# Interleaving the RG-LRU convolution, gates and scans with the input projection: ordering of the vector engine's steps

A Trainium2 kernel in raw Bass, reviewed for correctness before it was run.

## The reference

~~~python
import math
import jax, jax.numpy as jnp
from jax import lax
import numpy as np
D_MODEL = 1024
BATCH = 1
SEQ = 128
DEPTH = 2
DEC_BATCH = 1
DEC_SEQ = 512
PAST_LEN = 256
GRID_W = 64
HEAD_DIM = 64
W_A = D_MODEL // 4
W_B = D_MODEL // 2
W_C = D_MODEL - W_A - W_B
H_A = W_A // HEAD_DIM
HD_A = HEAD_DIM
RWKV_DECAY_LORA = 64
RWKV_ICLR_LORA = 64
RWKV_GATE_LORA = 128
DECAY_SCALE = 0.606531
H_B = W_B // HEAD_DIM
DV = HEAD_DIM
DK = HEAD_DIM // 2
ROPE_PAIRS = DK // 4
ROPE_BASE = 10000.0
Q_BLOCK = 128
LRU_BW = HEAD_DIM
LRU_BLOCKS = W_C // LRU_BW
CONV_W = 4
CONV_LEFT = 2
LRU_C = 8.0
PEER_HEADS = 8
PEER_N_KEYS = 128
PEER_TOPK = 16
PEER_DQ = 256
N_EXPERTS = PEER_N_KEYS ** 2
PEER_BLOCK = 128
D_IN = 3 * W_A + 3 * W_B + 2 * W_C
SPLIT_POINTS = (W_A, 2 * W_A, 3 * W_A, 3 * W_A + W_B, 3 * W_A + 2 * W_B, 3 * W_A + 3 * W_B, 3 * W_A + 3 * W_B + W_C)
RMS_EPS = 1e-6
GN_EPS = 64e-5
kernel_name = 'hybrid_diffusion_rwkv7_diffattn_rglru_peer_step'
def rmsnorm(x, g, eps=RMS_EPS):
    xf = x.astype(jnp.float32)
    y = xf * lax.rsqrt(jnp.mean(xf * xf, axis=-1, keepdims=True) + eps)
    return (y * g.astype(jnp.float32)).astype(x.dtype)
def head_layernorm(x, g, eps=GN_EPS):
    xf = x.astype(jnp.float32)
    mu = jnp.mean(xf, axis=-1, keepdims=True)
    var = jnp.mean(jnp.square(xf - mu), axis=-1, keepdims=True)
    return ((xf - mu) * lax.rsqrt(var + eps) * g.astype(jnp.float32)).astype(x.dtype)
def l2_normalize(x):
    xf = x.astype(jnp.float32)
    return (xf * lax.rsqrt(jnp.maximum(jnp.sum(xf * xf, axis=-1, keepdims=True), 1e-12))).astype(x.dtype)
def adaln_params(cond, w, b):
    m = jax.nn.silu(cond) @ w + b
    return jnp.split(m[:, None, :], 6, axis=-1)
def axial_rope_tables(T):
    rows = T // GRID_W
    row = jnp.repeat(jnp.arange(rows), GRID_W).astype(jnp.float32)
    col = jnp.tile(jnp.arange(GRID_W), rows).astype(jnp.float32)
    inv = ROPE_BASE ** (-jnp.arange(ROPE_PAIRS, dtype=jnp.float32) / ROPE_PAIRS)
    ang = jnp.concatenate([row[:, None] * inv, col[:, None] * inv], axis=-1)
    return jnp.cos(ang), jnp.sin(ang)
def apply_axial_rope(x, cos, sin):
    x1 = x[..., 0::2]
    x2 = x[..., 1::2]
    c = cos[None, :, None, None, :].astype(x.dtype)
    s = sin[None, :, None, None, :].astype(x.dtype)
    return jnp.stack([x1 * c - x2 * s, x1 * s + x2 * c], axis=-1).reshape(x.shape)
def blocked_diff_attention(q, k, v, lam):
    B, H, Sq = q.shape[:3]
    nb = Sq // Q_BLOCK
    qb = jnp.moveaxis(q.reshape(B, H, nb, Q_BLOCK, 2, DK), 2, 0)
    scale = DK ** -0.5
    def one_block(qi):
        s = jnp.einsum('bhqcd,bhkcd->bhcqk', qi, k).astype(jnp.float32) * scale
        p = jax.nn.softmax(s, axis=-1)
        p = p[:, :, 0] - lam * p[:, :, 1]
        return jnp.einsum('bhqk,bhkd->bhqd', p.astype(v.dtype), v)
    o = lax.map(one_block, qb)
    return jnp.moveaxis(o, 0, 2).reshape(B, H, Sq, DV)
def rwkv7_scan(r, w, k, v, kk, a, s0, reverse):
    xs = (jnp.swapaxes(r, 0, 1), jnp.swapaxes(w, 0, 1), jnp.swapaxes(k, 0, 1),
          jnp.swapaxes(v, 0, 1), jnp.swapaxes(kk, 0, 1), jnp.swapaxes(a, 0, 1))
    def step(S, inp):
        r_t, w_t, k_t, v_t, kk_t, a_t = inp
        sa = jnp.einsum('bhij,bhj->bhi', S, -kk_t)
        S = (S * w_t[:, :, None, :] + sa[..., None] * (kk_t * a_t)[:, :, None, :]
             + v_t[..., None] * k_t[:, :, None, :])
        return S, jnp.einsum('bhij,bhj->bhi', S, r_t)
    s_last, o = lax.scan(step, s0, xs, reverse=reverse)
    return jnp.swapaxes(o, 0, 1), s_last
def rwkv7_mixer(h, r, k, v, lp, s0):
    B, T, _ = h.shape
    shp = (B, T, H_A, HD_A)
    rh = r.reshape(shp)
    kh = k.reshape(shp)
    vh = v.reshape(shp)
    kk = l2_normalize((k * lp['rwkv_kk']).reshape(shp))
    o_sum = None
    states = []
    for d in range(2):
        w = jnp.exp(-DECAY_SCALE * jax.nn.sigmoid(lp['rwkv_w0'][d] + jnp.tanh(h @ lp['rwkv_wA'][d]) @ lp['rwkv_wB'][d]))
        a = jax.nn.sigmoid(lp['rwkv_a0'][d] + (h @ lp['rwkv_aA'][d]) @ lp['rwkv_aB'][d])
        kd = k * (1.0 + (a - 1.0) * lp['rwkv_ka'])
        o, s_last = rwkv7_scan(rh, w.reshape(shp), kd.reshape(shp), vh, kk, a.reshape(shp), s0[:, d], reverse=(d == 1))
        o_sum = o if o_sum is None else o_sum + o
        states.append(s_last)
    o = head_layernorm(o_sum, lp['rwkv_ln_g'].reshape(H_A, HD_A))
    bonus = jnp.sum(rh * kh * lp['rwkv_rk'], axis=-1, keepdims=True) * vh
    g = jax.nn.sigmoid(h @ lp['rwkv_gA']) @ lp['rwkv_gB']
    out = (o + bonus).reshape(B, T, W_A) * g
    return out, jnp.stack(states, axis=1)
def diff_attention_mixer(q, k, v, lp, lam_init, rope, ctx_k, ctx_v):
    B, T, _ = q.shape
    qh = q.reshape(B, T, H_B, 2, DK)
    kh = k.reshape(B, T, H_B, 2, DK)
    vh = v.reshape(B, T, H_B, DV)
    if rope is not None:
        cos, sin = rope
        qh = apply_axial_rope(qh, cos, sin)
        kh = apply_axial_rope(kh, cos, sin)
    k_new = jnp.transpose(kh.reshape(B, T, H_B, 2 * DK), (0, 2, 1, 3))
    v_new = jnp.transpose(vh, (0, 2, 1, 3))
    if ctx_k is None:
        k_all, v_all = k_new, v_new
    else:
        k_all = jnp.concatenate([ctx_k, k_new], axis=2)
        v_all = jnp.concatenate([ctx_v, v_new], axis=2)
    Sk = k_all.shape[2]
    f32 = jnp.float32
    lam = (jnp.exp(jnp.sum(lp['diff_lq1'].astype(f32) * lp['diff_lk1'].astype(f32)))
           - jnp.exp(jnp.sum(lp['diff_lq2'].astype(f32) * lp['diff_lk2'].astype(f32))) + lam_init)
    o = blocked_diff_attention(jnp.transpose(qh, (0, 2, 1, 3, 4)), k_all.reshape(B, H_B, Sk, 2, DK), v_all, lam)
    o = rmsnorm(o, lp['diff_subln_g'], eps=1e-5) * (1.0 - lam_init)
    out = jnp.transpose(o, (0, 2, 1, 3)).reshape(B, T, W_B)
    return out, k_new, v_new
def centred_depthwise_conv(x, w, b):
    T = x.shape[1]
    xp = jnp.pad(x, ((0, 0), (CONV_LEFT, CONV_W - 1 - CONV_LEFT), (0, 0)))
    y = b
    for j in range(CONV_W):
        y = y + xp[:, j:j + T] * w[j]
    return y
def linear_scan(a, b, h0, reverse):
    def step(h, ab):
        h = ab[0] * h + ab[1]
        return h, h
    h_last, hs = lax.scan(step, h0, (jnp.swapaxes(a, 0, 1), jnp.swapaxes(b, 0, 1)), reverse=reverse)
    return jnp.swapaxes(hs, 0, 1), h_last
def rglru_mixer(xc, gc, lp, s0):
    B, T, _ = xc.shape
    xconv = centred_depthwise_conv(xc, lp['lru_conv_w'], lp['lru_conv_b'])
    xg = xconv.reshape(B, T, LRU_BLOCKS, LRU_BW)
    h_sum = None
    states = []
    for d in range(2):
        gate_r = jax.nn.sigmoid(jnp.einsum('btgi,gij->btgj', xg, lp['lru_wa'][d]).reshape(B, T, W_C) + lp['lru_ba'][d])
        gate_i = jax.nn.sigmoid(jnp.einsum('btgi,gij->btgj', xg, lp['lru_wx'][d]).reshape(B, T, W_C) + lp['lru_bx'][d])
        log_a = -LRU_C * gate_r.astype(jnp.float32) * jax.nn.softplus(-lp['lru_lambda'][d].astype(jnp.float32))
        a = jnp.exp(log_a).astype(xc.dtype)
        bterm = (jnp.sqrt(-jnp.expm1(2.0 * log_a)) * (gate_i * xconv).astype(jnp.float32)).astype(xc.dtype)
        hs, h_last = linear_scan(a, bterm, s0[:, d], reverse=(d == 1))
        h_sum = hs if h_sum is None else h_sum + hs
        states.append(h_last)
    y = h_sum * jax.nn.gelu(gc, approximate=False)
    return y, jnp.stack(states, axis=1)
def token_mixers(h, lp, lam_init, rope, ctx_k, ctx_v, s_rwkv0, s_lru0):
    proj = h @ lp['w_in']
    r_a, k_a, v_a, q_b, k_b, v_b, x_c, g_c = jnp.split(proj, SPLIT_POINTS, axis=-1)
    out_a, s_rwkv = rwkv7_mixer(h, r_a, k_a, v_a, lp, s_rwkv0)
    out_b, k_new, v_new = diff_attention_mixer(q_b, k_b, v_b, lp, lam_init, rope, ctx_k, ctx_v)
    out_c, s_lru = rglru_mixer(x_c, g_c, lp, s_lru0)
    y = jnp.concatenate([out_a, out_b, out_c], axis=-1) @ lp['w_out']
    return y, k_new, v_new, s_rwkv, s_lru
def peer_ffn(h, wq, sub_keys, u_tab, v_tab):
    B, T, D = h.shape
    n = B * T
    x = h.reshape(n, D)
    q = (x @ wq).reshape(n, PEER_HEADS, 2, PEER_DQ // 2)
    s = jnp.einsum('nhcd,hckd->nhck', q, sub_keys).astype(jnp.float32)
    s1, i1 = lax.top_k(s[:, :, 0], PEER_TOPK)
    s2, i2 = lax.top_k(s[:, :, 1], PEER_TOPK)
    cand = (s1[..., :, None] + s2[..., None, :]).reshape(n, PEER_HEADS, PEER_TOPK * PEER_TOPK)
    cidx = (i1[..., :, None] * PEER_N_KEYS + i2[..., None, :]).reshape(n, PEER_HEADS, PEER_TOPK * PEER_TOPK)
    top, pos = lax.top_k(cand, PEER_TOPK)
    idx = jnp.take_along_axis(cidx, pos, axis=-1)
    gate = jax.nn.softmax(top, axis=-1).astype(h.dtype)
    nb = n // PEER_BLOCK
    def one_block(args):
        xb, ib, gb = args
        act = jax.nn.gelu(jnp.einsum('nd,nhkd->nhk', xb, u_tab[ib]), approximate=False)
        return jnp.einsum('nhk,nhkd->nd', gb * act, v_tab[ib])
    y = lax.map(one_block, (x.reshape(nb, PEER_BLOCK, D),
                            idx.reshape(nb, PEER_BLOCK, PEER_HEADS, PEER_TOPK),
                            gate.reshape(nb, PEER_BLOCK, PEER_HEADS, PEER_TOPK)))
    return y.reshape(B, T, D)
def trunk_layer(x, mod, lp, lam_init, rope, ctx_k, ctx_v, s_rwkv0, s_lru0):
    sh1, sc1, g1, sh2, sc2, g2 = mod
    h = rmsnorm(x, lp['norm1_g']) * (1.0 + sc1) + sh1
    y, k_new, v_new, s_rwkv, s_lru = token_mixers(h, lp, lam_init, rope, ctx_k, ctx_v, s_rwkv0, s_lru0)
    x = x + g1 * y
    h2 = rmsnorm(x, lp['norm2_g']) * (1.0 + sc2) + sh2
    x = x + g2 * peer_ffn(h2, lp['peer_wq'], lp['peer_keys'], lp['peer_u'], lp['peer_v'])
    return x, k_new, v_new, s_rwkv, s_lru
def setup_inputs(seed: int = 0) -> dict:
    key = jax.random.key(seed)
    ks = iter(jax.random.split(key, 64))
    f32 = jnp.float32
    def nrm(shape, scale):
        return jax.random.normal(next(ks), shape, f32) * scale
    def gain(shape):
        return 1.0 + nrm(shape, 0.02)
    u_lam = jax.random.uniform(next(ks), (DEPTH, 2, W_C), f32, 0.9, 0.999)
    p_lam = u_lam ** (1.0 / LRU_C)
    lru_lambda = jnp.log(p_lam) - jnp.log1p(-p_lam)
    return {
        'x_prompt': nrm((BATCH, SEQ, D_MODEL), 1.0),
        'x_sample': nrm((DEC_BATCH, DEC_SEQ, D_MODEL), 1.0),
        'c': nrm((DEC_BATCH, D_MODEL), 1.0),
        'cache_k': nrm((DEC_BATCH, DEPTH, H_B, PAST_LEN, 2 * DK), 1.0),
        'cache_v': nrm((DEC_BATCH, DEPTH, H_B, PAST_LEN, DV), 1.0),
        'state_rwkv': nrm((DEC_BATCH, DEPTH, 2, H_A, HD_A, HD_A), 0.3),
        'state_lru': nrm((DEC_BATCH, DEPTH, 2, W_C), 0.5),
        'c_ctx': nrm((D_MODEL,), 1.0),
        'mod_w': nrm((DEPTH, D_MODEL, 6 * D_MODEL), 0.5 * D_MODEL ** -0.5),
        'mod_b': nrm((DEPTH, 6 * D_MODEL), 0.02),
        'norm1_g': gain((DEPTH, D_MODEL)),
        'norm2_g': gain((DEPTH, D_MODEL)),
        'w_in': nrm((DEPTH, D_MODEL, D_IN), D_MODEL ** -0.5),
        'w_out': nrm((DEPTH, W_A + W_B + W_C, D_MODEL), (W_A + W_B + W_C) ** -0.5),
        'rwkv_w0': nrm((DEPTH, 2, W_A), 0.5),
        'rwkv_wA': nrm((DEPTH, 2, D_MODEL, RWKV_DECAY_LORA), D_MODEL ** -0.5),
        'rwkv_wB': nrm((DEPTH, 2, RWKV_DECAY_LORA, W_A), 0.5 * RWKV_DECAY_LORA ** -0.5),
        'rwkv_a0': nrm((DEPTH, 2, W_A), 0.5),
        'rwkv_aA': nrm((DEPTH, 2, D_MODEL, RWKV_ICLR_LORA), D_MODEL ** -0.5),
        'rwkv_aB': nrm((DEPTH, 2, RWKV_ICLR_LORA, W_A), 0.5 * RWKV_ICLR_LORA ** -0.5),
        'rwkv_gA': nrm((DEPTH, D_MODEL, RWKV_GATE_LORA), D_MODEL ** -0.5),
        'rwkv_gB': nrm((DEPTH, RWKV_GATE_LORA, W_A), RWKV_GATE_LORA ** -0.5),
        'rwkv_kk': 0.85 + nrm((DEPTH, W_A), 0.05),
        'rwkv_ka': 1.0 + nrm((DEPTH, W_A), 0.05),
        'rwkv_rk': nrm((DEPTH, H_A, HD_A), 0.1),
        'rwkv_ln_g': gain((DEPTH, W_A)),
        'diff_lq1': nrm((DEPTH, DK), 0.1),
        'diff_lk1': nrm((DEPTH, DK), 0.1),
        'diff_lq2': nrm((DEPTH, DK), 0.1),
        'diff_lk2': nrm((DEPTH, DK), 0.1),
        'diff_subln_g': gain((DEPTH, DV)),
        'lru_conv_w': nrm((DEPTH, CONV_W, W_C), 0.5),
        'lru_conv_b': nrm((DEPTH, W_C), 0.02),
        'lru_wa': nrm((DEPTH, 2, LRU_BLOCKS, LRU_BW, LRU_BW), LRU_BW ** -0.5),
        'lru_ba': nrm((DEPTH, 2, W_C), 0.02),
        'lru_wx': nrm((DEPTH, 2, LRU_BLOCKS, LRU_BW, LRU_BW), LRU_BW ** -0.5),
        'lru_bx': nrm((DEPTH, 2, W_C), 0.02),
        'lru_lambda': lru_lambda,
        'peer_wq': nrm((DEPTH, D_MODEL, PEER_HEADS * PEER_DQ), D_MODEL ** -0.5),
        'peer_keys': nrm((DEPTH, PEER_HEADS, 2, PEER_N_KEYS, PEER_DQ // 2), (PEER_DQ // 2) ** -0.5),
        'peer_u': nrm((DEPTH, N_EXPERTS, D_MODEL), D_MODEL ** -0.5),
        'peer_v': nrm((DEPTH, N_EXPERTS, D_MODEL), 0.25),
        'final_norm_g': gain((D_MODEL,)),
    }
def reference(x_prompt, x_sample, c, cache_k, cache_v, state_rwkv, state_lru, c_ctx,
              mod_w, mod_b, norm1_g, norm2_g, w_in, w_out,
              rwkv_w0, rwkv_wA, rwkv_wB, rwkv_a0, rwkv_aA, rwkv_aB, rwkv_gA, rwkv_gB,
              rwkv_kk, rwkv_ka, rwkv_rk, rwkv_ln_g,
              diff_lq1, diff_lk1, diff_lq2, diff_lk2, diff_subln_g,
              lru_conv_w, lru_conv_b, lru_wa, lru_ba, lru_wx, lru_bx, lru_lambda,
              peer_wq, peer_keys, peer_u, peer_v, final_norm_g):
    Bp = x_prompt.shape[0]
    Ts = x_sample.shape[1]
    rope = axial_rope_tables(Ts)
    zero_rwkv = jnp.zeros((Bp, 2, H_A, HD_A, HD_A), x_prompt.dtype)
    zero_lru = jnp.zeros((Bp, 2, W_C), x_prompt.dtype)
    xp = x_prompt
    xs = x_sample
    ks_list, vs_list, sr_list, sl_list = [], [], [], []
    for l in range(DEPTH):
        lp = {
            'w_in': w_in[l], 'w_out': w_out[l], 'norm1_g': norm1_g[l], 'norm2_g': norm2_g[l],
            'rwkv_w0': rwkv_w0[l], 'rwkv_wA': rwkv_wA[l], 'rwkv_wB': rwkv_wB[l],
            'rwkv_a0': rwkv_a0[l], 'rwkv_aA': rwkv_aA[l], 'rwkv_aB': rwkv_aB[l],
            'rwkv_gA': rwkv_gA[l], 'rwkv_gB': rwkv_gB[l], 'rwkv_kk': rwkv_kk[l], 'rwkv_ka': rwkv_ka[l],
            'rwkv_rk': rwkv_rk[l], 'rwkv_ln_g': rwkv_ln_g[l],
            'diff_lq1': diff_lq1[l], 'diff_lk1': diff_lk1[l], 'diff_lq2': diff_lq2[l], 'diff_lk2': diff_lk2[l],
            'diff_subln_g': diff_subln_g[l],
            'lru_conv_w': lru_conv_w[l], 'lru_conv_b': lru_conv_b[l], 'lru_wa': lru_wa[l], 'lru_ba': lru_ba[l],
            'lru_wx': lru_wx[l], 'lru_bx': lru_bx[l], 'lru_lambda': lru_lambda[l],
            'peer_wq': peer_wq[l], 'peer_keys': peer_keys[l], 'peer_u': peer_u[l], 'peer_v': peer_v[l],
        }
        lam_init = 0.8 - 0.6 * math.exp(-0.3 * l)
        mod_p = adaln_params(c_ctx[None, :], mod_w[l], mod_b[l])
        mod_s = adaln_params(c, mod_w[l], mod_b[l])
        xp, k_l, v_l, sr_l, sl_l = trunk_layer(xp, mod_p, lp, lam_init, None, None, None, zero_rwkv, zero_lru)
        xs, _, _, _, _ = trunk_layer(xs, mod_s, lp, lam_init, rope, cache_k[:, l], cache_v[:, l],
                                     state_rwkv[:, l], state_lru[:, l])
        ks_list.append(k_l)
        vs_list.append(v_l)
        sr_list.append(sr_l)
        sl_list.append(sl_l)
    y_prompt = rmsnorm(xp, final_norm_g)
    y_sample = rmsnorm(xs, final_norm_g)
    new_cache_k = jnp.stack(ks_list, axis=1)
    new_cache_v = jnp.stack(vs_list, axis=1)
    new_state_rwkv = jnp.stack(sr_list, axis=1)
    new_state_lru = jnp.stack(sl_list, axis=1)
    return (y_prompt, y_sample, new_cache_k, new_cache_v, new_state_rwkv, new_state_lru)
_drawn_inputs = setup_inputs
def setup_inputs(seed=0):
    import zlib
    import numpy as np
    out = dict(_drawn_inputs(seed))
    spreads = {}
    factors = {'state_rwkv': 8.0,
     'norm2_g': 6.572,
     'rwkv_kk': 5.88,
     'rwkv_ln_g': 23.499,
     'diff_lq1': 3.801,
     'diff_lk1': 4.35,
     'diff_lq2': 5.001,
     'diff_lk2': 5.413,
     'diff_subln_g': 8.0,
     'lru_ba': 8.0,
     'lru_bx': 6.411,
     'final_norm_g': 21.549,
     'state_lru': 3.153}
    for name, (base, spread) in spreads.items():
        noise = np.random.default_rng([zlib.crc32(name.encode()), seed]).standard_normal(out[name].shape)
        drawn = base * np.exp(spread * noise) if base else spread * noise
        out[name] = __import__('jax').numpy.asarray(drawn.astype(out[name].dtype))
    for name, factor in factors.items():
        out[name] = (out[name] * factor).astype(out[name].dtype)
    return out
~~~

## The kernel before

This version failed with a data race:

~~~text
RaceCondition: Single-core race (core 0)
READ(proj_18) without proper synchronization with prior op WRITE(proj_18) which is DVE instruction #37, but this READ is only synchronized with DVE instructions through #36.
Prior Instruction I-1882 : DVE TensorCopy wait:S[proj_sums_ready]>=1 out=[dt.float32@proj_18_set+8960:[[14080, 128], [1, 640]]] in=[dt.float32@ps_set:[[4096, 128], [512, 2], [1, 320]]]  update:S[proj_sums_taken]++1
Current Instruction I-1893 : DVE TensorScalarPtr out=[dt.float32@proj_18_set+7680:[[14080, 128], [1, 640]]] in=[dt.float32@proj_18_set+8960:[[14080, 128], [1, 640]], dt.float32@vec_3_set+85:[[245, 128], [1, 1]], dt.float32@vec_3_set+89:[[245, 128], [1, 1]]] op0=AluOpType.mult reverse0=False op1=AluOpType.add reverse1=False apply_transpose=False is_tensor_scalar_addr=False is_scalar_tensor_tensor=False is_tensor_tensor_scan=False negate_second_output=False  update:S[proj_lru_steps]++1
~~~

Parts that the change does not touch are left out, as marked.

~~~python
from contextlib import ExitStack
import numpy as np
import concourse.bass as bass
from concourse import mybir
F32 = mybir.dt.float32
U32 = mybir.dt.uint32
F32R = mybir.dt.float32r
BF16 = mybir.dt.bfloat16
ALU = mybir.AluOpType
ACT = mybir.ActivationFunctionType
AX = mybir.AxisListType
P = 128
D = 1024
DEPTH = 2
NS = 512
NPR = 128
NT = NS + NPR
TILES = NT // P
PAST = 256
GRID_W = 64
KC = D // P
HD = 64
CA = 2
HA = 4
HB = 8
CB = 4
DK = 32
CC = 2
DECAY_SCALE = 0.606531
CH = 64
PH = 8
TOPK = 16
NKEY = 128
LRU_C = 8.0
RMS_EPS = 1e-6
SUB_EPS = 1e-5
GN_EPS = 64e-5
NEG = -3.0e38
R0, K0, V0, Q0, B0, X0, G0, LW, LA, LG = 0, 2, 4, 6, 10, 14, 16, 18, 19, 20
NPROJ = 21
BH0, KH0 = X0, LW
VTOK = 768
CI = {}
# ... lines 44 to 48 left out
NKEEP = 4 * P
VI = {}
# ... lines 51 to 56 left out
NVEC = _at
class Counter:
    def __init__(self, eng, sem):
        self.eng, self.sem, self.n = eng, sem, 0
    def did(self, inst):
        inst.then_inc(self.sem, 1)
        self.n += 1
    def wait(self):
        self.eng.wait_ge(self.sem, self.n)
    def then(self, inst):
        self.did(inst)
        self.wait()
class Program:
    def __init__(self, nc, ctx, dram):
# ... lines 71 to 73 left out
    def sem(self, name):
        s = self.phase.enter_context(self.nc.semaphore(name))
# ... lines 76 to 93 left out
    def sb(self, st, name, shape, dt=F32):
        self.n += 1
        return st.enter_context(self.nc.sbuf_tensor(f"{name}_{self.n}", shape, dt))
# ... lines 97 to 141 left out
def gemm(g, name, weights, n_out, R, SR, rhs, take, source, prefetch=None):
    nc = g.nc
    w_in = [g.sem(f"{name}_w_loaded{i}") for i in range(R)]
    w_hi, w_lo, ready, taken = (g.sem(f"{name}_{x}") for x in ("w_high", "w_low", "sums_ready", "sums_taken"))
    with ExitStack() as st, nc.Block() as block:
        before = source(st)
# ... lines 148 to 177 left out
        def _(pe):
            before["tensor"](pe)
            def chunk(j, h, kc):
                w = (hi[:, j % SR, kc, :], lo[:, j % SR, kc, :])
                return split3(pe, g.ps[:, 2 * j + h, 0:H2], w, [x[:, kc, h * H2:(h + 1) * H2] for x in rhs],
                              start=(kc == 0), stop=(kc == KC - 1))
            def column(i, j):
                pe.wait_ge(w_lo, i * R + (j + 1 + R))
                pe.wait_ge(taken, i * R + (j + 1))
                for h in range(2):
                    for kc in range(KC):
# ... lines 189 to 198 left out
            for j in range(SR, R):
                column(0, j)
            with pe.Fori(0, n_out // R - 1) as i:
                for j in range(R):
                    column(i + 1, j)
        @block.vector
        def _(ve):
            ve.sem_inc(taken, R)
            def low(i, j):
                i, j = i + j // R, j % R
# ... lines 209 to 211 left out
            def turn(i, last):
                for j in range(R):
                    ve.wait_ge(ready, i * R + (j + 1 + SR))
                    take(ve, i * R + j, g.ps[:, 2 * j:2 * j + 2, 0:H2]).then_inc(taken, 1)
                    if not (last and j + SR >= R):
                        low(i, j + SR)
# ... lines 218 to 224 left out
MP = 512
NM = 6 * D // MP
NEARLY = 2 * D // MP
NLATE = NM - NEARLY
MG = 32
MC = P // MG
class Modulation:
    def __init__(self, g, st, weights, out, n, ring):
# ... lines 233 to 236 left out
        self.w_in = [g.sem(f"mod_w_loaded{i}") for i in range(ring)]
        self.used, self.row, self.turned, self.taken = (
            g.sem(f"mod_{x}") for x in ("halves_used", "row_taken", "transposed", "columns_taken"))
    def load(self, sync, pieces):
# ... lines 241 to 256 left out
    def turn(self, pe, i):
        pe.wait_ge(self.row, i + 1)
        if i >= 1:
            pe.wait_ge(self.taken, i)
        for c in range(MP // P):
            mm = pe.matmul(self.g.ps[:, 7, 2 * c:2 * c + 2], self.rows[:, i % 2, c * P:(c + 1) * P], self.g.groups[:, :],
# ... lines 263 to 269 left out
    def take_columns(self, act, i):
        n = MP // P
        act.wait_ge(self.turned, i + 1)
        self.g.nc.scalar.activation(self.out[:, i * n:(i + 1) * n, :], self.g.ps[:, 7, 0:2 * n], ACT.Copy).then_inc(self.taken, 1)
    def on_tensor(self, pe, i):
        if i < self.n:
# ... lines 276 to 369 left out
            ve.tensor_tensor(raw(kc), g.xT[:, kc, :], rs[:, 0, :], ALU.mult).then_inc(scaled, 1)
            if low is not None and kc >= 1:
                lower(kc - 1)
        if low is not None:
            lower(KC - 1)
    return {"scalar_first": scalar_first, "scalar": scalar, "tensor": tensor, "vector_first": lambda ve: None, "vector": vector,
            "chunk_low": lowed}
def split_programs(g, name, src, hi, lo):
    nc = g.nc
    high, low = g.sem(f"{name}_high"), g.sem(f"{name}_low")
    def highs(act, chunks):
        for kc in chunks:
            nc.scalar.activation(hi[:, kc, :], src[:, kc, :], ACT.Copy).then_inc(high, 1)
    def lows(ve, chunks):
        for kc in chunks:
            ve.wait_ge(high, kc + 1)
            ve.tensor_tensor(lo[:, kc, :], src[:, kc, :], hi[:, kc, :].bitcast(F32), ALU.subtract).then_inc(low, 1)
    first, rest = range(KC // 2), range(KC // 2, KC)
    return {"scalar_first": lambda act: highs(act, first), "scalar": lambda act: highs(act, rest), "tensor": lambda pe: None,
            "vector_first": lambda ve: lows(ve, first), "vector": lambda ve: lows(ve, rest), "chunk_low": low}
VP = 256
PROJ_ORDER = [*range(X0, X0 + 4), LW, LA, LG, *range(R0, Q0 + 2), *range(Q0 + 2, X0)]
PROJ_RING = 3
class Recurrence:
    GATE_COLUMN = (5, 7, 10, 12)
    SEQS = ((0, NS), (NS, NT))
    def __init__(self, g, st, l):
        self.g, self.l = g, l
        self.wl, self.zero, self.conv, self.gate_mm, self.gate_tk = (
            g.sem(f"lru_{x}") for x in ("w_loaded", "w_zero", "conv", "gates_summed", "gates_taken"))
        self.roots_in, self.a_steps, self.finished, self.gel, self.out_st = (
            g.sem(f"lru_{x}") for x in ("roots_wanted", "a_steps", "finished", "gelu", "stored"))
        self.w = g.sb(st, "lruw", [P, 2, 2, CC, P])
        self.last = g.sb(st, "last", [P, 2, CC])
        spare = g.vtok[:, :, :].rearrange("p t n -> p (t n)").rearrange("p (s n) -> p s n", n=NT)
        late = [g.proj[:, Q0 + 2 + s, :] for s in range(6)]
        self.xc = late[4:6]
        self.ga, self.gi, self.a = ([late[s], spare[:, s, :], late[s], spare[:, s, :]] for s in range(3))
        self.h = [late[3], spare[:, 3, :], spare[:, 4, :], spare[:, 5, :]]
    def zero_weights(self, pool):
        pool.memset(self.w[:, :, :, :, :], 0.0).then_inc(self.zero, 1)
    def load(self, sync):
        sync.wait_ge(self.zero, 1)
        for q in range(2):
            for half in range(2):
                sync.dma_start(self.w[half * HD:(half + 1) * HD, q, :, :, half * HD:(half + 1) * HD],
                               self.g.dram["lru_w"][self.l, q, half]).then_inc(self.wl, 16)
    def store(self, sync):
        sync.wait_ge(self.finished, 2 * CC)
        sync.dma_start(self.g.dram["new_lru"][self.l], self.last[:, :, :]).then_inc(self.out_st, 16)
        sync.wait_ge(self.out_st, 16)
    def convolve(self, ve, k, c):
        w = lambda j: self.g.v("convw", 2 * j + c, 2 * j + c + 1)
        x, o = self.g.proj[:, X0 + c, :], self.xc[c]
        k.then(ve.tensor_scalar(o, x, w(2), self.g.v("convb", c, c + 1), ALU.mult, ALU.add))
        for j in (0, 1, 3):
            for a, b in self.SEQS:
                to, of = (slice(a + 2 - j, b), slice(a, b - 2 + j)) if j < 2 else (slice(a, b - 1), slice(a + 1, b))
                i = ve.scalar_tensor_tensor(o[:, to], x[:, of], w(j), o[:, to], ALU.mult, ALU.add)
                if j == 3 and a == NS:
                    i.then_inc(self.conv, 1)
                else:
                    k.did(i)
            k.wait()
    def gates(self, pe, column):
        for u, first in enumerate(self.GATE_COLUMN):
            q = column - first
            if q in (0, 1):
                c, dr = divmod(u, 2)
                pe.wait_ge(self.wl, 64)
                pe.wait_ge(self.conv, c + 1)
                if u or q:
                    pe.wait_ge(self.gate_tk, 2 * u + q)
                for bank, (x, y) in enumerate(self.SEQS):
                    mm = pe.matmul(self.g.ps[:, 2 * PROJ_RING + bank, 0:y - x], self.w[:, q, dr, c, :], self.xc[c][:, x:y], start=True, stop=True)
                mm.then_inc(self.gate_mm, 1)
    def on_scalar(self, act, column, taken):
        nc, v = self.g.nc, self.g.v
        sums = self.g.flat[:, 1024 * PROJ_RING:1024 * PROJ_RING + NT]
        if column == 4:
            act.wait_ge(taken, 4)
            for c in range(CC):
                x = self.g.proj[:, G0 + c, :]
                nc.scalar.activation(x, x, ACT.Gelu).then_inc(self.gel, 1)
        for u, first in enumerate(self.GATE_COLUMN):
            c, dr = divmod(u, 2)
            col = 2 * dr + c
            ga, decay = self.ga[u], self.g.nsp[:, col:col + 1]
            if column == first + 3:
                act.wait_ge(self.roots_in, u + 1)
                nc.scalar.activation(ga, ga, ACT.Sqrt).then_inc(self.a_steps, 1)
        for u, first in enumerate(self.GATE_COLUMN):
            c, dr = divmod(u, 2)
            col = 2 * dr + c
            ga, decay = self.ga[u], self.g.nsp[:, col:col + 1]
            if column == first:
                act.wait_ge(self.gate_mm, 2 * u + 1)
                if u >= 2:
                    act.wait_ge(self.finished, u - 1)
                nc.scalar.activation(ga, sums, ACT.Sigmoid, bias=v("ba", col, col + 1)).then_inc(self.gate_tk, 1)
            if column == first + 1:
                act.wait_ge(self.gate_mm, 2 * u + 2)
                nc.scalar.activation(self.gi[u], sums, ACT.Sigmoid, bias=v("bx", col, col + 1)).then_inc(self.gate_tk, 1)
                act.wait_ge(self.gate_tk, 2 * u + 1)
                nc.scalar.activation(self.a[u], ga, ACT.Exp, scale=decay).then_inc(self.a_steps, 1)
                nc.scalar.activation(self.h[u], ga, ACT.Tanh, scale=decay).then_inc(self.a_steps, 1)
    def a_steps_of(self, u, root):
        before = [x for x in range(4) if self.GATE_COLUMN[x] + 1 <= self.GATE_COLUMN[u] + (2 if root else 1)]
        roots = [x for x in range(4) if self.GATE_COLUMN[x] + 3 <= self.GATE_COLUMN[u] + (3 if root else 1)]
        return 2 * len(before) + len(roots)
    def on_vector(self, ve, k, column):
        v = self.g.v
        if column in (2, 3):
            self.convolve(ve, k, column - 2)
        for u, first in enumerate(self.GATE_COLUMN):
            c, dr = divmod(u, 2)
            col = 2 * dr + c
            ga, gi, a, h = self.ga[u], self.gi[u], self.a[u], self.h[u]
            if column == first + 4:
                ve.wait_ge(self.a_steps, self.a_steps_of(u, True))
                k.then(ve.tensor_tensor(gi, ga, gi, ALU.mult))
                for j, (x, y) in enumerate(self.SEQS):
                    init = v("h0", col, col + 1) if j == 0 else 0.0
                    o, aa, bb = h[:, x:y], a[:, x:y], gi[:, x:y]
                    if dr:
                        o, aa, bb = o[:, ::-1], aa[:, ::-1], bb[:, ::-1]
                    k.did(ve.tensor_tensor_scan(o, aa, bb, init, ALU.mult, ALU.add))
                k.wait()
                e = NT - 1 if dr == 0 else NS
                ve.tensor_copy(self.last[:, dr, c:c + 1], h[:, e:e + 1]).then_inc(self.finished, 1)
                if dr:
                    ve.wait_ge(self.gel, c + 1)
                    k.then(ve.tensor_tensor(h, h, self.h[u - 1], ALU.add))
                    x = self.g.proj[:, G0 + c, :]
                    k.did(ve.tensor_tensor(x, x, h, ALU.mult))
        for u, first in enumerate(self.GATE_COLUMN):
            c, dr = divmod(u, 2)
            ga, gi, a, h = self.ga[u], self.gi[u], self.a[u], self.h[u]
            if column == first + 2:
                ve.wait_ge(self.a_steps, self.a_steps_of(u, False))
                k.then(ve.tensor_tensor(ga, a, a, ALU.mult))
                k.then(ve.scalar_tensor_tensor(h, ga, 1.0, h, ALU.add, ALU.mult))
                ve.tensor_scalar(ga, h, -1.0, None, ALU.mult).then_inc(self.roots_in, 1)
                k.did(ve.tensor_tensor(gi, gi, self.xc[c], ALU.mult))
def proj_gemm(g, l):
    nc, d, R = g.nc, g.dram, PROJ_RING
    w_in = [g.sem(f"proj_w_loaded{i}") for i in range(R)]
    w_hi, w_lo, ready, taken, steps = (g.sem(f"proj_{x}") for x in ("w_high", "w_low", "sums_ready", "sums_taken", "lru_steps"))
    with ExitStack() as st, nc.Block() as block:
        norm = norm_programs(g, st, "norm1", g.h2[0], lambda kc, c: g.gain[:, 0, kc, c:c + 1],
                             lambda kc, c: g.modT[:, kc, c:c + 1], low=g.h2[1])
        raw = g.sb(st, "proj_raw", [P, R, KC, P])
        hi = g.sb(st, "proj_hi", [P, R, KC, P], F32R)
        lo = g.sb(st, "proj_lo", [P, R, KC, P], F32R)
        lru = Recurrence(g, st, l)
        @block.gpsimd
        def _(pool):
            lru.zero_weights(pool)
        @block.sync
        def _(sync):
            for n in range(NPROJ):
                if n >= R:
                    sync.wait_ge(w_lo, n - R + 1)
                sync.dma_start(raw[:, n % R, :, :], d["w_proj"][l, n]).then_inc(w_in[n % R], 16)
                if n == R - 1:
                    lru.load(sync)
            lru.store(sync)
        @block.scalar
        def _(act):
            def high(n):
                act.wait_ge(w_in[n % R], 16 * (n // R + 1))
                if n >= R:
                    act.wait_ge(ready, n - R + 1)
                nc.scalar.activation(hi[:, n % R, :, :], raw[:, n % R, :, :], ACT.Copy).then_inc(w_hi, 1)
            norm["scalar_first"](act)
            for n in range(R):
                high(n)
            norm["scalar"](act)
            for n in range(NPROJ):
                lru.on_scalar(act, n, taken)
                if n + R < NPROJ:
                    high(n + R)
        @block.tensor
        def _(pe):
            norm["tensor"](pe)
            def chunk(n, h, kc):
                w = (hi[:, n % R, kc, :], lo[:, n % R, kc, :])
                return split3(pe, g.ps[:, 2 * (n % R) + h, 0:H2], w, [x[:, kc, h * H2:(h + 1) * H2] for x in g.h2],
                              start=(kc == 0), stop=(kc == KC - 1))
            pe.wait_ge(w_lo, R)
            for kc in range(KC):
                pe.wait_ge(norm["chunk_low"], kc + 1)
                for n in range(R):
                    for h in range(2):
                        mm = chunk(n, h, kc)
                    if kc == KC - 1:
                        mm.then_inc(ready, 1)
            for n in range(R, NPROJ):
                pe.wait_ge(w_lo, n + 1)
                pe.wait_ge(taken, n - R + 1)
                for h in range(2):
                    for kc in range(KC):
                        mm = chunk(n, h, kc)
                    if h == 0:
                        lru.gates(pe, n)
                mm.then_inc(ready, 1)
        @block.vector
        def _(ve):
            k = Counter(ve, steps)
            def low(n):
                ve.wait_ge(w_hi, n + 1)
                ve.tensor_tensor(lo[:, n % R, :, :], raw[:, n % R, :, :], hi[:, n % R, :, :].bitcast(F32), ALU.subtract).then_inc(w_lo, 1)
            for n in range(R):
                low(n)
            norm["vector"](ve)
            for n in range(NPROJ):
                ve.wait_ge(ready, n + 1)
                ve.tensor_copy(g.proj[:, PROJ_ORDER[n], :].rearrange("p (h n) -> p h n", n=H2),
                               g.ps[:, 2 * (n % R):2 * (n % R) + 2, 0:H2]).then_inc(taken, 1)
                if n + R < NPROJ:
                    low(n + R)
                lru.on_vector(ve, k, n)
def vtok_stage(g, l, rope):
    nc, d = g.nc, g.dram
    w_in, w_hi, w_lo, ready, taken = (g.sem(f"vtok_{x}") for x in ("w_loaded", "w_high", "w_low", "ready", "taken"))
    NP = VTOK // VP
    with ExitStack() as st, nc.Block() as block:
        raw = g.sb(st, "wv", [P, KC, VP])
        hi = g.sb(st, "wvh", [P, 2, KC, VP], F32R)
        lo = g.sb(st, "wvl", [P, 2, KC, VP], F32R)
        @block.sync
        def _(sync):
            for c in range(NP):
                if c:
                    sync.wait_ge(w_lo, c)
                sync.dma_start(raw[:, :, :], d["w_v"][l, :, :, c * VP:(c + 1) * VP]).then_inc(w_in, 16)
            cs, perm, loaded = rope
            at = CI["cos"][0]
            sync.dma_start(cs[:, :, :], d["consts"][:, at:at + 2 * NS]).then_inc(loaded, 16)
            sync.dma_start(perm[:, :], d["consts"][:, CI["perm"][0]:CI["perm"][0] + P]).then_inc(loaded, 16)
        @block.scalar
        def _(act):
            for c in range(NP):
                act.wait_ge(w_in, 16 * (c + 1))
                if c >= 2:
                    act.wait_ge(ready, TILES * (c - 1))
                nc.scalar.activation(hi[:, c % 2, :, :], raw[:, :, :], ACT.Copy).then_inc(w_hi, 1)
        @block.tensor
        def _(pe):
            for c in range(NP):
                pe.wait_ge(w_lo, c + 1)
                for t in range(TILES):
                    n = c * TILES + t
                    if n >= 8:
                        pe.wait_ge(taken, n - 7)
                    for kc in range(KC):
                        mm = split3(pe, g.ps[:, n % 8, 0:VP], [x[:, kc, t * P:(t + 1) * P] for x in g.h2],
                                    [x[:, c % 2, kc, :] for x in (hi, lo)], start=(kc == 0), stop=(kc == KC - 1))
                    mm.then_inc(ready, 1)
        @block.vector
        def _(ve):
            def low(c):
                ve.wait_ge(w_hi, c + 1)
                ve.tensor_tensor(lo[:, c % 2, :, :], raw[:, :, :], hi[:, c % 2, :, :].bitcast(F32), ALU.subtract).then_inc(w_lo, 1)
            low(0)
            low(1)
            for c in range(NP):
                for t in range(TILES):
                    n = c * TILES + t
                    ve.wait_ge(ready, n + 1)
                    ve.tensor_copy(g.vtok[:, t, c * VP:(c + 1) * VP], g.ps[:, n % 8, 0:VP]).then_inc(taken, 1)
                if c + 2 < NP:
                    low(c + 2)
ROPE_MODS = 2
def rope_stage(g, l, mod, rope):
    nc, d = g.nc, g.dram
    cs, perm, loaded = rope
    caches, out_done = g.sem("caches_loaded"), g.sem("cache_stored")
    rot, cosd, sind = g.sem("rotated"), g.sem("cos_done"), g.sem("sin_done")
    added = g.sem("rope_added")
    with ExitStack() as st, nc.Block() as block:
        tmp = g.sb(st, "ropetmp", [P, 2, 2, NS])
        @block.sync
        def _(sync):
            mod.load(sync, range(1))
            sync.dma_start(g.kctx[:, :, :], d["cache_k"][l]).then_inc(caches, 16)
            sync.dma_start(g.vctx[:, :, :], d["cache_v"][l]).then_inc(caches, 16)
            sync.dma_start(d["new_v"][l], g.vtok[:, TILES - 1, 256:VTOK]).then_inc(out_done, 16)
            sync.dma_start(d["new_k"][l], g.proj[:, B0:B0 + CB, NS:NT]).then_inc(out_done, 16)
            mod.load(sync, range(1, ROPE_MODS + 1))
            sync.wait_ge(caches, 32)
            sync.wait_ge(out_done, 32)
        @block.scalar
        def _(act):
            for c in range(CC):
                nc.scalar.activation(g.outT[:, CA + CB + c, :], g.proj[:, G0 + c, :], ACT.Copy)
            for i in range(ROPE_MODS):
                mod.on_scalar(act, i)
        @block.tensor
        def _(pe):
            pe.wait_ge(loaded, 32)
            for c in range(8):
                if c >= 2:
                    pe.wait_ge(sind, c - 1)
                pe.matmul(g.ps[:, c % 2, :], perm[:, :], g.proj[:, Q0 + c, 0:NS], start=True, stop=True).then_inc(rot, 1)
                if c in (5, 7):
                    mod.on_tensor(pe, c // 2 - 2)
        @block.gpsimd
        def _(pool):
            pool.wait_ge(loaded, 32)
            for c in range(8):
                if c >= 2:
                    pool.wait_ge(added, c - 1)
                pool.tensor_tensor(tmp[:, 0, c % 2, :], g.proj[:, Q0 + c, 0:NS], cs[:, 0, :], ALU.mult).then_inc(cosd, 1)
        @block.vector
        def _(ve):
            for c in range(8):
                scale = DK ** -0.5 if Q0 + c < B0 else 1.0
                ve.wait_ge(rot, c + 1)
                ve.scalar_tensor_tensor(tmp[:, 1, c % 2, :], g.ps[:, c % 2, :], scale, cs[:, 1, :], ALU.mult, ALU.mult).then_inc(sind, 1)
                ve.wait_ge(sind, c + 1)
                ve.wait_ge(cosd, c + 1)
                ve.scalar_tensor_tensor(g.proj[:, Q0 + c, 0:NS], tmp[:, 0, c % 2, :], scale, tmp[:, 1, c % 2, :],
                                        ALU.mult, ALU.add).then_inc(added, 1)
            ve.tensor_scalar(g.proj[:, Q0:B0, NS:NT], g.proj[:, Q0:B0, NS:NT], DK ** -0.5, None, ALU.mult)
def head_sums(g, pe, src, ready, done, n_chunks=CA, first_bank=0):
    for c in range(n_chunks):
        pe.wait_ge(ready, c + 1)
        for bank, (a, b) in enumerate(((0, NS), (NS, NT))):
            mm = pe.matmul(g.ps[:, first_bank + 2 * c + bank, 0:b - a], g.bones, src(c)[:, a:b], start=True, stop=True)
        mm.then_inc(done, 1)
def subln_stage(g):
# ... lines 702 to 847 left out
HOPS = [("pairs", "V"), ("lower", "VA"), ("square1", "VA"), ("square2", "VA"), ("square3", "VA"), ("square4", "VA"),
        ("square5", "V"), ("inverse", "V")] + [(x + str(i), "V") for i in range(2) for x in ("rhs", "sa", "state")]
XSUMS = ("square2", "square3", "square4", "square5")
SLOTS = [(step, dr, name, by) for step in range(TILES) for dr in range(2) for name, by in HOPS]
UNITS = [(h, t) for t in range(TILES) for h in range(HB)]
KH = 3 * P
# ... lines 854 to 865 left out
def mix_stage(g, l, keep):
# ... lines 867 to 875 left out
    A, B, C, W, S = 0, 1, 2, 3, 4
    OUT = CA * P
    with ExitStack() as st, nc.Block() as block:
# ... lines 879 to 1112 left out
        def _(ve):
            o = Counter(ve, own)
            def take(step, dr, name, products):
# ... lines 1116 to 1139 left out
                else:
# ... lines 1141 to 1147 left out
                    else:
# ... lines 1149 to 1156 left out
                        if i == 1:
                            out = g.outT[:, 0:CA, t * P:(t + 1) * P]
                            ve.wait_ge(local, products)
                            for bank in (A, B):
                                o.wait()
                                last = ve.tensor_tensor(out, out, g.ps[:, bank, OUT:OUT + CA * P].rearrange("p (c n) -> p c n", c=CA),
                                                        ALU.add)
# ... lines 1164 to 1208 left out
def rwkv_finish(g, keep):
    nc, v = g.nc, g.v
    ar, gt, pc = keep
    sb_, ss, steps, sq, roots = (g.sem(f"rwkv_out_{x}") for x in ("bonus_in", "summed", "steps", "squared", "roots"))
    taken, logs = g.sem("rwkv_out_taken"), g.sem("rwkv_out_logs")
    with ExitStack() as st, nc.Block() as block:
        bo = g.sb(st, "bo", [P, CA, NT])
        s2 = g.sb(st, "s2", [P, CA, NT])
        @block.tensor
        def _(pe):
            n = 0
            for src, sem in ((lambda c: bo[:, c, :], sb_), (lambda c: g.outT[:, c, :], None), (lambda c: s2[:, c, :], sq)):
                for c in range(CA):
                    if sem is not None:
                        pe.wait_ge(sem, c + 1)
                    if n >= 4:
                        pe.wait_ge(taken, n - 3)
                    for bank, (a, b) in enumerate(((0, NS), (NS, NT))):
                        mm = pe.matmul(g.ps[:, 2 * (n % 4) + bank, 0:b - a], g.bones, src(c)[:, a:b], start=True, stop=True)
# ... lines 1228 to 1230 left out
        def _(act):
            for c in range(CA):
                act.wait_ge(taken, 3 + c)
                nc.scalar.activation(s2[:, c, :], g.outT[:, c, :], ACT.Square).then_inc(sq, 1)
            for c in range(CA):
                act.wait_ge(taken, 5 + c)
                nc.scalar.activation(s2[:, c, :], s2[:, c, :], ACT.Ln).then_inc(logs, 1)
            for c in range(CA):
# ... lines 1239 to 1241 left out
        def _(ve):
# ... lines 1243 to 1247 left out
            for c in range(CA):
                ve.wait_ge(ss, c + 1)
                ve.tensor_tensor(bo[:, c, :], flat(c), g.proj[:, V0 + c, :], ALU.mult).then_inc(taken, 1)
            for c in range(CA):
                ve.wait_ge(ss, 3 + c)
                ve.scalar_tensor_tensor(g.outT[:, c, :], flat(2 + c), -1.0 / HD, g.outT[:, c, :], ALU.mult, ALU.add).then_inc(taken, 1)
            for c in range(CA):
                ve.wait_ge(ss, 5 + c)
                ve.tensor_scalar(s2[:, c, :], flat(4 + c), 1.0 / HD, GN_EPS, ALU.mult, ALU.add).then_inc(taken, 1)
            for c in range(CA):
                ve.wait_ge(roots, c + 1)
# ... lines 1259 to 1270 left out
AHEAD = 64
IN_SELECT = 52
U_RING = 4
SPARSE = 2
ND = NT - SPARSE * P
ORDER = [*range(TILES - SPARSE, TILES), *range(TILES - SPARSE)]
# ... lines 1277 to 1322 left out
DOTS_AHEAD = 96
SELECT_RING = 8
def select_stage(g, l, qT, sel, kt, loaded, hid, own):
# ... lines 1326 to 1332 left out
    NC = 2 * PH
    TAIL = P - TOPK // 2
    with ExitStack() as st, nc.Block() as block:
# ... lines 1336 to 1429 left out
        def _(ve):
# ... lines 1431 to 1436 left out
            def top16(n, values, scratch, best, index, t, replaced, found):
                for i in range(n):
                    k.did(ve.max(best[:, i, 0:8], values[:, i, :]))
                k.wait()
                for i in range(n):
                    k.did(ve.match_replace(scratch[:, i, :], best[:, i, 0:8], values[:, i, :], NEG))
                    k.did(ve.max_index(index[:, i, 0:8], best[:, i, 0:8], values[:, i, :]))
                    if i in replaced:
                        dots(t, replaced[i], replaced[i] + 1)
                k.wait()
                for i in range(n):
                    k.did(ve.max(best[:, i, 8:16], scratch[:, i, :]))
                k.wait()
                for i in range(n):
                    k.did(ve.max_index(index[:, i, 8:16], best[:, i, 8:16], scratch[:, i, :]))
                    if i in found:
                        dots(t, found[i], found[i] + 1)
                k.wait()
            both = v16[:, :, :].rearrange("p (h c) k -> p h c k", c=2)
            k.did(ve.tensor_copy(iota16[:, :, :, :].rearrange("p m k h -> p m (k h)"),
                                 g.iota[:, 0:TOPK].unsqueeze(2).broadcast_to([P, TOPK, TOPK * PH])))
            for t in range(TILES):
# ... lines 1459 to 1473 left out
                dots(t, 8, 10)
                k.wait()
                top16(PH, cand, c2, top, pos, t, {1: 10, 4: 11, 7: 12}, {2: 13, 6: 14})
                dots(t, 15, 16)
# ... lines 1478 to 1482 left out
                ve.tensor_tensor(res[:, 2, :, :], top[:, :, :], top[:, :, 0:1].broadcast_to([P, PH, TOPK]), ALU.subtract).then_inc(dif, 1)
                k.wait()
                k.did(ve.tensor_copy(hif[:, :, :, :], hi[:, :, :, :]))
                k.did(ve.tensor_scalar(late[:, 1, :, :], late[:, 0, :, :], float(TAIL), None, ALU.is_ge))
                dots(t, 16, 17)
                k.wait()
                k.did(ve.tensor_tensor(late[:, 0, :, :], late[:, 1, :, :], hif[:, 1, :, :], ALU.mult))
                k.did(ve.scalar_tensor_tensor(late[:, 2, :, :], hif[:, 1, :, :], -7.0, late[:, 1, :, :], ALU.add, ALU.mult))
                k.wait()
                k.did(ve.tensor_tensor(ranks[:, 0, :, :].rearrange("p k h -> p h k"), hif[:, 0, :, :], late[:, 2, :, :], ALU.add))
                k.did(ve.tensor_tensor(ranks[:, 1, :, :].rearrange("p k h -> p h k"), hif[:, 1, :, :], late[:, 0, :, :], ALU.subtract))
                dots(t, 17, 18)
                k.wait()
                for c in range(2):
                    k.did(ve.tensor_tensor(oh[:, c, :, :, :].rearrange("p m k h -> p m (k h)"),
# ... lines 1498 to 1500 left out
                dots(t, 18, 20)
                k.wait()
                for c in range(2):
                    k.did(ve.tensor_tensor(oh[:, c, :, :, :], oh[:, c, :, :, :],
                                           ids[:, c, :, :].unsqueeze(2).broadcast_to([P, TOPK, TOPK, PH]), ALU.mult))
                dots(t, 20, 21)
                k.wait()
                for n in (TOPK // 2, TOPK // 4, TOPK // 8):
                    for c in range(2):
                        k.did(ve.tensor_tensor(oh[:, c, 0:n, :, :], oh[:, c, 0:n, :, :], oh[:, c, n:2 * n, :, :], ALU.add))
                    if n > TOPK // 8:
                        dots(t, 23 - n // 4, 24 - n // 4)
                    k.wait()
                for c in range(2):
                    k.did(ve.tensor_tensor(res[:, c, :, :], oh[:, c, 0, :, :].rearrange("p k h -> p h k"),
# ... lines 1516 to 1518 left out
                dots(t, 23, 24)
                k.wait()
                k.then(ve.reciprocal(sm[:, 1, :], sm[:, 0, :]))
                each = sm[:, 1, :].unsqueeze(2).broadcast_to([P, PH, TOPK])
# ... lines 1523 to 1528 left out
GT_N = 32
TG = ND // GT_N
GB = 4
NG = NKEY // GB
H2 = NT // 2
OCT = 16
DUO = 2
PARTS = 3
def gates_stage(g, l, sel, hid, store, own):
    nc, d = g.nc, g.dram
    b_ready, a_ready, mm_ready, taken = (g.sem(f"gate_{x}") for x in ("b_onehots", "a_onehots", "products", "taken"))
    a_eq, steps = g.sem("gate_a_equal"), g.sem("gate_steps")
    N0 = IN_SELECT
    with ExitStack() as st, nc.Block() as block:
# ... lines 1543 to 1549 left out
        NO = GT_N // OCT
# ... lines 1551 to 1557 left out
        def _(ve):
            k = Counter(ve, steps)
            k.did(ve.tensor_copy(iota[:, :, :], g.iota.unsqueeze(2).broadcast_to([P, NKEY, DUO])))
            k.did(ve.tensor_copy(s16[:, 0:3, :], sel[:, :, 0:ND]))
            k.wait()
            for i in range(1, PARTS):
                last = sel[:, 2, 0:ND] if i == 1 else rest[:, 0, :]
# ... lines 1565 to 1583 left out
        def _(pe):
            def tile(t, q, i, last):
                n, slot = t + (N0 + 1), (q + 1) % U_RING
                for o in range(NO):
                    pe.wait_ge(a_ready, t * NO + (o + 1))
                    pe.wait_ge(b_ready, t * NO + (o + 1))
                    pe.wait_ge(taken, t * NO + (o + 1))
                    for m in range(OCT):
                        at = (4 + m // 4, (m % 4) * P)
# ... lines 1593 to 1607 left out
        def _(act):
            act.sem_inc(taken, 1)
            act.sem_inc(store[0], 16)
            act.sem_inc(store[1], 16)
            def tile(t, q, i, last):
# ... lines 1613 to 1615 left out
                for o in range(NO):
                    act.wait_ge(mm_ready, t * NO + (o + 3))
                    nc.scalar.activation(stage[:, b, :, o * OCT:(o + 1) * OCT],
                                         g.flat[:, OCT * P:2 * OCT * P].rearrange("p (n b) -> p b n", n=OCT), ACT.Copy).then_inc(taken, 1)
            turns(act, tile)
        @block.sync
        def _(sync):
            def tile(t, q, i, last):
                if not (last and q >= 2):
                    hid.load(sync, t + (N0 + U_RING), q)
                hid.spill(sync, t + N0, q % 2)
                sync.wait_ge(taken, t * NO + (NO + 1))
                sync.dma_start(d["gates"][:, :, bass.ds(t, 1), :],
                               stage[:, q % 2, :, :].rearrange("p (g b) n -> p g (b n)", b=GB).unsqueeze(2)).then_inc(store[q % 2], 16)
            turns(sync, tile)
RING = 8
DOTS = SPARSE * P - DOTS_AHEAD
ROWS = DOTS + SPARSE * P
PER_TURN = ROWS // NG
LEAD = 13
# ... lines 1636 to 1647 left out
def experts_stage(g, l, hid, gates_stored, own):
    nc, d = g.nc, g.dram
    YN = 2 * (ND // P)
# ... lines 1651 to 1661 left out
    with ExitStack() as st, nc.Block() as block:
# ... lines 1663 to 1670 left out
        LAST = NG - 1
# ... lines 1672 to 1926 left out
def build(nc, dram):
    ctx = ExitStack()
    with ctx:
        g = Program(nc, ctx, dram)
        g.ps = ctx.enter_context(nc.psum_tensor("ps", [P, 8, 512], F32))
# ... lines 1932 to 1948 left out
        y_out = ctx.enter_context(nc.semaphore("y_stored"))
# ... lines 1950 to 2050 left out
def kernel(**inputs):
# ... lines 2052 to 2054 left out
    L = DEPTH
# ... lines 2056 to 2078 left out
    x = np.concatenate([w["x_sample"][0], w["x_prompt"][0]], 0)
    lru = np.stack([w["lru_wa"], w["lru_wx"]], 1).reshape(L, 2, 2, CC, 2, HD, HD)
    blocks = [GB * q + b for half in ((0, 1), (2, 3)) for q in range(NG) for b in half]
    mod_w = w["mod_w"].reshape(L, KC, P, NM, MP)
    arrays = {
# ... lines 2084 to 2096 left out
        "rwkv_gB": w["rwkv_gB"],
        "lru_w": lru.transpose(0, 1, 4, 5, 2, 3, 6),
        "peer_wq": chunks(w["peer_wq"]),
        "peer_keys": w["peer_keys"].reshape(L, 2 * PH, NKEY, P).transpose(0, 3, 1, 2),
# ... lines 2101 to 2106 left out
    dram = {k: nc.dram_tensor(k, a.shape, F32, kind="ExternalInput").ap() for k, a in arrays.items()}
# ... lines 2108 to 2111 left out
    for k, s in outs.items():
        dram[k] = nc.dram_tensor(k, s, F32, kind="ExternalOutput").ap()
    dram["gates"] = nc.dram_tensor("gates", (P, NG, TG, GB * GT_N), F32, kind="Internal").ap()
    dram["hidden"] = nc.dram_tensor("hidden", (P, AHEAD, ND), F32, kind="Internal").ap()
# ... lines 2116 to 2126 left out
~~~

## The change

The RG-LRU branch runs inside the projection stage, so that its convolution, gates and scans fill gaps while later projection columns are summed. The change makes the vector engine wait for its own PSUM evacuation before the convolution reads the projected chunk. It also makes it wait for its own outstanding steps before the input term of each scan is formed. `taken` is passed to `on_vector` for that purpose.

~~~diff
--- before.py
+++ after.py
@@ -476,17 +476,19 @@
     def a_steps_of(self, u, root):
         before = [x for x in range(4) if self.GATE_COLUMN[x] + 1 <= self.GATE_COLUMN[u] + (2 if root else 1)]
         roots = [x for x in range(4) if self.GATE_COLUMN[x] + 3 <= self.GATE_COLUMN[u] + (3 if root else 1)]
         return 2 * len(before) + len(roots)
-    def on_vector(self, ve, k, column):
+    def on_vector(self, ve, k, column, taken):
         v = self.g.v
         if column in (2, 3):
+            ve.wait_ge(taken, column - 1)
             self.convolve(ve, k, column - 2)
         for u, first in enumerate(self.GATE_COLUMN):
             c, dr = divmod(u, 2)
             col = 2 * dr + c
             ga, gi, a, h = self.ga[u], self.gi[u], self.a[u], self.h[u]
             if column == first + 4:
+                k.wait()
                 ve.wait_ge(self.a_steps, self.a_steps_of(u, True))
                 k.then(ve.tensor_tensor(gi, ga, gi, ALU.mult))
                 for j, (x, y) in enumerate(self.SEQS):
                     init = v("h0", col, col + 1) if j == 0 else 0.0
@@ -587,9 +589,9 @@
                 ve.tensor_copy(g.proj[:, PROJ_ORDER[n], :].rearrange("p (h n) -> p h n", n=H2),
                                g.ps[:, 2 * (n % R):2 * (n % R) + 2, 0:H2]).then_inc(taken, 1)
                 if n + R < NPROJ:
                     low(n + R)
-                lru.on_vector(ve, k, n)
+                lru.on_vector(ve, k, n, taken)
 def vtok_stage(g, l, rope):
     nc, d = g.nc, g.dram
     w_in, w_hi, w_lo, ready, taken = (g.sem(f"vtok_{x}") for x in ("w_loaded", "w_high", "w_low", "ready", "taken"))
     NP = VTOK // VP
~~~

## The check

The check is the build for the chip, then a run in the instruction-level simulator with its race detector on. The run must end, and the outputs must be finite and agree with the reference within bounds. The ways it can end:

A. it passes
B. a data race: two accesses to the same memory (SBUF, PSUM or DRAM) that nothing orders, a PSUM bank conflict among them
C. a semaphore race: a wait that different increments can meet, or an increment or clear that is not ordered with a wait and can change what the wait sees
D. deadlock or hang: instructions wait on each other for ever, whether the build finds the cycle, the simulator stops, or the run times out
E. NaN or inf turns up in an output or on the way
F. wrong values: finite, but they differ from the reference by more than the check allows
G. a read of memory that was never written or still holds another tile's data, or an access out of bounds
H. the build refuses the kernel: no space, an operand or instruction that the hardware rules do not allow, or a check of the builder such as low-precision accumulation
I. the chip stops the program with an error

## The review, before the run

**Reported race.** `PROJ_ORDER` starts with chunks 14, 15, 16, 17, so columns 0 and 1 write the two convolution inputs. They raise `taken` to 1 and 2. `ve.wait_ge(taken, column - 1)` asks for 1 at column 2 and 2 at column 3, exactly the copies that `convolve` reads. Only VectorE increments `taken`, in order, and both increments are issued before the waits, so they cannot hang.

**Later vector read-after-write.**
- In `convolve`, each tap ends with `k.wait()`. The last piece signals `conv` instead of `steps`, but later `k.then` calls cover it before VectorE reads `xc`.
- `gi * xc` is only `k.did` at column first+2, and `gi` is read again at first+4. The new `k.wait()` closes this for columns 7→9, 9→11, 12→14 and 14→16.
- `ga`, then `h`, then `-h` are separated by `k.then`. The scans are followed by `k.wait()` before `last` and the sum over directions read `h`.
- The product with the gelu output waits on `gel`, which ACT raises only after `taken` reached 4.

**`a_steps` counts.** ACT's order is exp0, tanh0 (2), sqrt0 (3), exp1, tanh1 (5), sqrt1 (6), exp2, tanh2 (8), sqrt2 (9), exp3, tanh3 (11), sqrt3 (12). `a_steps_of(u, False)` gives 2, 5, 8, 11, and with `True` it gives 3, 6, 9, 12. All match.

**Reused buffers.**
- `ga[2]`, `gi[2]` and `a[2]` reuse the buffers of u=0 after `finished` reaches 1. Those of u=3 follow `finished` 2. Both signals come after the scans have completed.
- Columns 15 to 20 write chunks 8 to 13. The u=2 reads of `late[0..2]` end in column 14 with waits, and `h[0]` is last read in column 11 under `k.then`.
- `xc[1]` is last read by VectorE in column 14. That read is covered by column 16's `k.wait()` before column 20 overwrites it. PE's reads end in column 13 and are ordered by `ready`.
- `spare` is `vtok`, 5·768 = 6·640 columns, and it is filled only in the next block.

**PSUM.** Projections use banks 0–5 and gates use 6–7. ACT's `sums` is flat 3072 to 3712, which is bank 6 plus 128 columns of bank 7. PE waits for `gate_tk` at 2u+q before overwriting, and ACT waits for `gate_mm` at 2u+1 or 2u+2.

**Deadlock.** VectorE at column n needs `high(n+3)`, issued after `on_scalar(n)`. Of VectorE's work, that waits only on earlier columns: `taken` 4 from column 3 for column 4, `roots_in` from first+2 for the root at first+3, `finished` 1 from column 9 for column 10, and `finished` 2 from column 11 for column 12. Gate sums come from the middle of PE column n, which needs `taken` n-2. No cycle. The store waits for `finished` 4, and four copies raise it.

**Values and initialisation.** The taps are x[t-2], x[t-1], x[t], x[t+1], with the sequences kept apart at 512. Minus (a²+1)·tanh(log a) equals 1−a² and stays nonnegative, so the root is safe. Reverse scans end at column `NS` for the prompt's state. The block-diagonal weights are zeroed before the four loads, and PE waits for 64. `rope_stage` copies the result to `outT` after the block.

**Least trusted place.** For dr=1, `ve.tensor_copy(self.last...)` reads one column of `h`, and `k.then(ve.tensor_tensor(h, h, self.h[u - 1], ALU.add))` overwrites it with no wait on that copy. This is a same-engine write-after-read on an engine the Trainium skill (ScalarE/VectorE queues, "PSUM — Partial Sum Buffer") describes as strict FIFO. The skill's measured VectorE hazard ("VectorE: DVE Perf Modes") is read-after-write, which is also the kind the detector reported. The earlier read should therefore precede the write, but a strict detector could object. Stages not shown are a smaller risk.

Chances: A 0.70, B 0.14, C 0.02, D 0.02, E 0.02, F 0.05, G 0.02, H 0.02, I 0.01.

Forecast: A.

## The result

The version failed with a data race.

~~~text
RaceCondition: Single-core race (core 0)
WRITE(vtok_19) without proper synchronization with prior op READ(vtok_19) which is DVE instruction #90, but this WRITE is only synchronized with DVE instructions through #89.
Prior Instruction I-1982 : DVE TensorCopy wait:S[proj_lru_steps]>=24 out=[dt.float32@last_31_set+2:[[4, 128], [1, 1]]] in=[dt.float32@vtok_19_set+2432:[[3840, 128], [1, 1]]]  update:S[lru_finished]++1
Current Instruction I-1984 : DVE TensorTensor wait:S[lru_gelu]>=1 out=[dt.float32@vtok_19_set+1920:[[3840, 128], [1, 640]]] in=[dt.float32@vtok_19_set+1920:[[3840, 128], [1, 640]], dt.float32@proj_18_set+7040:[[14080, 128], [1, 640]]] op=AluOpType.add  update:S[proj_lru_steps]++1
~~~

## The repair

A later version passed the same check. Against the failing version:

~~~diff
--- before.py
+++ after.py
@@ -495,18 +495,19 @@
                     o, aa, bb = h[:, x:y], a[:, x:y], gi[:, x:y]
                     if dr:
                         o, aa, bb = o[:, ::-1], aa[:, ::-1], bb[:, ::-1]
                     k.did(ve.tensor_tensor_scan(o, aa, bb, init, ALU.mult, ALU.add))
                 k.wait()
                 e = NT - 1 if dr == 0 else NS
                 ve.tensor_copy(self.last[:, dr, c:c + 1], h[:, e:e + 1]).then_inc(self.finished, 1)
                 if dr:
                     ve.wait_ge(self.gel, c + 1)
+                    ve.wait_ge(self.finished, u + 1)
                     k.then(ve.tensor_tensor(h, h, self.h[u - 1], ALU.add))
                     x = self.g.proj[:, G0 + c, :]
                     k.did(ve.tensor_tensor(x, x, h, ALU.mult))
         for u, first in enumerate(self.GATE_COLUMN):
             c, dr = divmod(u, 2)
             ga, gi, a, h = self.ga[u], self.gi[u], self.a[u], self.h[u]
             if column == first + 2:
                 ve.wait_ge(self.a_steps, self.a_steps_of(u, False))
                 k.then(ve.tensor_tensor(ga, a, a, ALU.mult))
@@ -580,18 +581,20 @@
             k = Counter(ve, steps)
             def low(n):
                 ve.wait_ge(w_hi, n + 1)
                 ve.tensor_tensor(lo[:, n % R, :, :], raw[:, n % R, :, :], hi[:, n % R, :, :].bitcast(F32), ALU.subtract).then_inc(w_lo, 1)
             for n in range(R):
                 low(n)
             norm["vector"](ve)
             for n in range(NPROJ):
                 ve.wait_ge(ready, n + 1)
+                if PROJ_ORDER[n] in range(Q0 + 2, X0):
+                    k.wait()
                 ve.tensor_copy(g.proj[:, PROJ_ORDER[n], :].rearrange("p (h n) -> p h n", n=H2),
                                g.ps[:, 2 * (n % R):2 * (n % R) + 2, 0:H2]).then_inc(taken, 1)
                 if n + R < NPROJ:
                     low(n + R)
                 lru.on_vector(ve, k, n, taken)
 def vtok_stage(g, l, rope):
     nc, d = g.nc, g.dram
     w_in, w_hi, w_lo, ready, taken = (g.sem(f"vtok_{x}") for x in ("w_loaded", "w_high", "w_low", "ready", "taken"))
     NP = VTOK // VP
~~~

## Which parts matter

Each of these was run through the same check:

- only the part of the repair at lines 504 to 504 (from `k.then(ve.tensor_tensor(h, h, self.h[u - 1], ALU.add))`) of the failing version: passed the check
- only the part of the repair at lines 589 to 589 (from `ve.tensor_copy(g.proj[:, PROJ_ORDER[n], :].rearrange("p (h n) -> p h n`) of the failing version: failed with a data race, as before

## Why

The fault is in `on_vector`, in the block for `column == first + 4`, when the direction is reversed (`dr` = 1):

`ve.tensor_copy(self.last[:, dr, c:c + 1], h[:, e:e + 1]).then_inc(self.finished, 1)`

`ve.wait_ge(self.gel, c + 1)`

`k.then(ve.tensor_tensor(h, h, self.h[u - 1], ALU.add))`

The copy reads one column of `h`, and the add overwrites all of `h`. Nothing between them waits for the copy. The copy raises `finished`, not `steps`, and no counted step stands between it and the add, so no `k.wait()` there could reach it. The wait on `gel` is for ScalarE's work. The wait inside `k.then` comes after the add.

The message pins the trip. `vtok_19_set+1920` is 3·640, so it is `spare[:, 3, :]`, which is `self.h[1]`. The copy's source is 2432 = 1920 + 512, the column `NS` that `e` takes when `dr` is 1. Its output at `last` +2 is `dr` = 1, `c` = 0. The add's other input at 7040 = 11·640 is chunk 11, `late[3]`, which is `self.h[0]`. This is u = 1, at column 7 + 4 = 11.

The step count agrees:
- Each of the two `convolve` calls counts 6 steps: one product and five of the six tap pieces. The last piece signals `conv` instead. That makes 12.
- Column 7 adds 3, giving 15.
- Column 9 adds 3 for the scan of u = 0 and 3 for the root input of u = 1, giving 21.
- Column 11 adds the product and two scans, giving 24.

The copy therefore carries `wait:S[proj_lru_steps]>=24`. That wait covers the second scan, the instruction just before the copy. The detector then finds the write ordered through #89, while the copy is #90.

The same lines stood in the version before. Its run stopped at the earlier read-after-write in `convolve`, which the change closed, so the next unordered pair came to light.

The repair's `ve.wait_ge(self.finished, u + 1)` removes the fault. The copies raise `finished` in the order u = 0, 1, 2, 3, all on VectorE. At u = 1 the wait asks for 2, which only the copy just issued can supply, and at u = 3 it asks for 4. It cannot hang, since each increment precedes its wait in the same queue. It is a real completion wait on the reader, so it orders the two accesses and does not merely hide them from the detector. The run with only this part passed.

The `k.wait()` before the evacuation of chunks 8 to 13 has nothing to do with this failure. Alone it failed with a data race as before, and the check passes without it. It strengthens ordering that the code already has: the reads of the `late` buffers are covered by earlier waits.

The run does not show whether u = 3 would have been reported too. Its code is identical, so it needs the same wait. What values the failing version would have produced is also not settled, because the detector stopped the run.

## On a chip

Nothing shown establishes harm on a chip: the Trainium skill page on VectorE measures a same-engine read-after-write without a semaphore returning stale data, but no write-after-read, and the PSUM page calls the VectorE queue strict FIFO. The copy reads one element per partition ahead of a 640-element add, so a wrong result looks unlikely. If the write did overtake the read, `new_lru` would hold the sum of both directions in place of the reverse state.

## The review in hindsight

The review named the exact pair, the copy into `last` and the in-place add, as the least trusted place, and said that no wait stood between them. It still chose A and gave B only 0.14.

The step that went wrong is "which is also the kind the detector reported. The earlier read should therefore precede the write". The read probably does precede the write on the chip, but the review took the FIFO queue and one reported read-after-write as a sign that the detector would probably let a write-after-read on one engine pass on queue order, while granting that "a strict detector could object". Nothing checked that.

The first message already showed the rule in use. Both instructions there were DVE, in program order, and still the READ was "only synchronized with DVE instructions through #36". The detector counts DVE instructions up to the latest one that a wait or an explicit drain covers and gives no credit for queue order beyond that. Applied to the add, the last wait on VectorE's own work is `k.wait()` after the scans, which reaches the second scan, one instruction short of the copy; the later wait on `gel` is for ScalarE. The pair is then reported whichever side is the write.

The review's counts for `a_steps`, the gate semaphores and the reuse of the `late` buffers are borne out: the single wait at the add was enough to pass.

## What to carry to other kernels

When a race report concerns two instructions of one engine, apply its rule to reads followed by writes as well: the detector here objected to a same-engine write-after-read although the queue order was plain. For every in-place update, find the waits the engine made before it, see whose work each one covers, and check that they reach the most recent reader of that buffer on each engine that reads it. Look hardest at readers that signal a different semaphore from the running step counter, because waits on the counter need not reach them. After one race is fixed, expect the next in the code the earlier run did not reach.
